# A change to a kernel

A Trainium2 kernel in Tile for eight cores. Each change is traced through the code before it is run; then its result is given, and at the end why.

## The inputs

From the reference program:

~~~python
D_MODEL = 1024
BATCH = 1
SEQ = 512
DEPTH = 1
GRID_W = 64
CTX_LEN = 256
EPS = 1e-6
NEG_INF = -1e30
NA_HEADS = 8
NA_HEAD_DIM = 64
NA_WIDTH = NA_HEADS * NA_HEAD_DIM
NA_WIN_ROWS = 8
NA_WIN_COLS = 16
ROPE_THETA = 10000.0
LRU_WIDTH = D_MODEL
LRU_BLOCKS = 8
LRU_BLOCK = LRU_WIDTH // LRU_BLOCKS
LRU_CONV = 4
LRU_C = 8.0
N_GROUPS = 4
EXPERTS_PER_GROUP = 8
N_EXPERTS = N_GROUPS * EXPERTS_PER_GROUP
TOP_K = 2
D_EXPERT = 512
MOE_BLOCK = 256
K_OFF = 0
V_OFF = K_OFF + NA_WIDTH
LX_OFF = V_OFF + NA_WIDTH
CTX_COLS = LX_OFF + LRU_WIDTH
Q_OFF = CTX_COLS
LG_OFF = Q_OFF + NA_WIDTH
GA_OFF = LG_OFF + LRU_WIDTH
GB_OFF = GA_OFF + D_MODEL
PROJ_COLS = GB_OFF + D_MODEL
kernel_name = 'hybrid_natten_rglru_hmoe_dit_block'
~~~

The reference program's inputs, by name, type and shape, before any split over the cores:

~~~text
x: bfloat16 [1, 512, 1024]
c: bfloat16 [1, 1024]
ctx: bfloat16 [1, 256, 1024]
c_ctx: bfloat16 [1024]
w_mod: bfloat16 [1, 1024, 6144]
b_mod: bfloat16 [1, 6144]
g_mix: bfloat16 [1, 1024]
g_ffn: bfloat16 [1, 1024]
w_in: bfloat16 [1, 1024, 5632]
rpb: bfloat16 [1, 8, 15, 31]
conv_w: bfloat16 [1, 4, 1024]
conv_b: bfloat16 [1, 1024]
lru_wa: bfloat16 [1, 2, 8, 128, 128]
lru_ba: bfloat16 [1, 2, 1024]
lru_wx: bfloat16 [1, 2, 8, 128, 128]
lru_bx: bfloat16 [1, 2, 1024]
lru_lambda: bfloat16 [1, 2, 1024]
w_up_attn: bfloat16 [1, 512, 1024]
w_up_lru: bfloat16 [1, 1024, 1024]
w_out: bfloat16 [1, 1024, 1024]
router_group_w: bfloat16 [1, 1024, 4]
router_group_b: bfloat16 [1, 4]
router_expert_w: bfloat16 [1, 1024, 32]
router_expert_b: bfloat16 [1, 32]
expert_w_gate: bfloat16 [1, 32, 1024, 512]
expert_w_up: bfloat16 [1, 32, 1024, 512]
expert_w_down: bfloat16 [1, 32, 512, 1024]
g_final: bfloat16 [1024]
~~~

## The kernel

This version passes the check below.

~~~python
from contextlib import ExitStack
import ml_dtypes
import numpy as np
from concourse import mybir
import concourse.bass as bass
from concourse.kernels.custom_comms.mesh import (
    tile_mesh_allgather_device,
    tile_mesh_alltoall_device,
)
BF = mybir.dt.bfloat16
F32 = mybir.dt.float32
F16 = mybir.dt.float16
I32 = mybir.dt.int32
ALU = mybir.AluOpType
ACT = mybir.ActivationFunctionType
AX = mybir.AxisListType
GROUPS = [list(range(8))]
EPS = 1e-6
C = 64
SHARE = {}
for _names in (
    ("xt", "gates", "erz"), ("wmod", "gx"), ("hT", "xs"),
    ("av", "w1_2"), ("a2", "w3_2"), ("ix", "ye"), ("mm", "w2_2"), ("uu", "w2_3"),
    ("wo0", "w1_3"), ("wo1", "w3_3"), ("early", "w2_1"), ("ea", "eh"), ("el", "part"), ("w3_0", "of"),
    ("junk0", "lg", "junk2"), ("junk1", "g2", "xo"), ("wKQ", "hs", "gxh", "xnT", "ye2"), ("wLX", "ysrc"), ("pe", "ez1"), ("gatei", "tg"), ("pT", "x2f", "xf"),
    ("wLG", "yT"), ("wGA", "x1h"), ("wGB", "tmpf"), ("wua", "hid"), ("gg", "wrf"), ("cs", "x2"),
    ("t12", "wul"), ("dg", "wrh"), ("bm", "wrg"), ("krot", "xh"), ("qrot", "zs"), ("mask", "wrl"), ("xlp", "olru"),
):
    for _n in _names:
        SHARE[_n] = _names[0]
def input_shard_spec():
    ax = ("core_a", "core_b", "hbm")
    return {
        "rpb": (None, ax, None, None),
        "conv_w": (None, None, ax),
        "conv_b": (None, ax),
        "lru_wa": (None, None, ax, None, None),
        "lru_wx": (None, None, ax, None, None),
        "lru_ba": (None, None, ax),
        "lru_bx": (None, None, ax),
        "lru_lambda": (None, None, ax),
        "w_up_attn": (None, None, ax),
        "w_up_lru": (None, None, ax),
    }
def _tables():
    t = np.arange(512)
    row, col = t % 8, t // 8
    inv = 10000.0 ** (-np.arange(16, dtype=np.float32) / 16)
    cs = np.zeros((128, 2, 512), np.float32)
    for part, scl in ((0, 1.0), (64, 0.125)):
        for half, pos in enumerate((row, col)):
            ang = inv[:, None].astype(np.float32) * pos[None, :].astype(np.float32)
            for s in range(2):
                o = part + half * 32 + s * 16
                cs[o:o + 16, 0] = np.cos(ang) * scl
                cs[o:o + 16, 1] = np.sin(ang) * (-scl if s == 0 else scl)
    cs = cs.reshape(128, 1024).astype(np.float16)
    mask = np.zeros((128, 3, 32, 8), np.float32)
    cl = 15 - np.arange(128) // 8
    for v, (i, base) in enumerate(((0, 0), (1, 8), (3, 32))):
        cq = 16 * i + cl
        st = np.clip(cq - 8, 0, 48)
        cp = base + np.arange(32)
        ok = (cp[None] >= st[:, None]) & (cp[None] < st[:, None] + 16)
        mask[:, v] = np.where(ok, 0.0, -1e30)[:, :, None]
    mask = mask.reshape(128, 768).astype(ml_dtypes.bfloat16)
    ident = np.eye(128, dtype=np.float32)
    tri = (np.arange(128)[:, None] < np.arange(128)[None, :]).astype(np.float32)
    swap = np.zeros((128, 128), np.float32)
    swap[np.arange(128), np.arange(128) ^ 16] = 1.0
    iota = np.tile(np.arange(1, 5 * C + 1, dtype=np.float32), (128, 1))
    off = np.tile(np.arange(4, dtype=np.float32) * C, (128, 4))
    iota = np.concatenate([iota, off + 1, 3 * C - off], 1)
    c16 = np.concatenate([ident, tri, np.ones((128, 128), np.float32), swap, iota], 1).astype(np.float16)
    return cs, mask, c16
def kernel(tc, ins, outs):
    nc = tc.nc
    pid = nc.partition_id()
    tile_t = pid // 2
    half = pid % 2
    cs_np, mask_np, c16_np = _tables()
    out = outs[0]
    V, A, P, T, S = nc.vector, nc.scalar, nc.gpsimd, nc.tensor, nc.sync
    def behind(ins_, *events):
        for ev in events:
            tc.add_manual_dep(ins_.ins, ev.ins.name, mybir.DependencyInfo(mybir.DependencyClass.Sync, mybir.DependencyReason.DATA), reason="pace")
        return ins_
    with ExitStack() as stack:
        sb = stack.enter_context(tc.sbuf_pool(name="sb", bufs=1))
        pp = stack.enter_context(tc.psum_pool(name="ps", bufs=8))
        dr = stack.enter_context(tc.tile_pool(name="dr", bufs=1, space=bass.MemoryType.DRAM))
        stack.enter_context(tc.manual_schedule())
        G8 = GROUPS
        cur = {}
        def open_block(outs_):
            if cur:
                cur["cm"].__exit__(None, None, None)
                cur.clear()
            if outs_:
                cur["cm"] = tc.collective(replica_groups=G8, shared_outs=outs_, sems=len(outs_))
                cur["cc"] = cur["cm"].__enter__()
                cur["n"] = 0
        def send(dst, src, **kw):
            cc = cur["cc"]
            sem = cc.sems[cur["n"]]
            cur["n"] += 1
            inc = cc.remote_dma_broadcast_einops(dst, src, remote_sem=sem, **kw)
            cc.wait_inc(sem, inc, acquire=[dst])
        def gather_(dst, src):
            send(dst, src, repeat="R p c -> S p R c")
        def a2a_(dst, src):
            send(dst, src, rearrange="R P S F -> S P R F")
        def t_(name, shape, dt):
            return sb.tile(shape, dt, name=name, tag=SHARE.get(name, name))
        def ps_(shape, dt=F32):
            return pp.tile(shape, dt, name="ps", tag="ps")
        PACE = [5.0]
        chain = []
        gate = []
        def ld(out_, in_, cost=0.8):
            d = S.dma_start(out=out_, in_=in_)
            if gate:
                behind(d, gate.pop())
            total = 0.0
            for prev, c_ in reversed(chain):
                total += c_
                if total > PACE[0]:
                    behind(d, prev)
                    break
            chain.append((d, cost))
            return d
        nhalf = t_("nhalf", [128, 8], F32)
        V.memset(nhalf[:], -0.5)
        onesf = t_("onesf", [1, 128], F32)
        V.memset(onesf[:], 1.0)
        warm = t_("warm", [128, 1], F32)
        A.activation(warm[:], nhalf[:, 0:1], ACT.Tanh)
        cT = t_("cT", [128, 8, 2], BF)
        ld(cT[:, :, 0], ins["c"][0].rearrange("(k p) -> p k", p=128), 0.45)
        ld(cT[:, :, 1], ins["c_ctx"].rearrange("(k p) -> p k", p=128), 0.45)
        lam = t_("lam", [128, 2], BF)
        ld(lam[:], ins["lru_lambda"][0].rearrange("d p -> p d"), 0.11)
        wmod = t_("wmod", [128, 6144], BF)
        wm1 = wmod[:, 0:2048].rearrange("p (k f) -> p k f", k=8)
        wm2 = wmod[:, 2048:6144].rearrange("p (k f) -> p k f", k=8)
        xt = t_("xt", [128, 6, 1024], BF)
        ld(xt[:, 0], ins["x"][0, 0:128, :])
        ld(wm1, ins["w_mod"][0][:, bass.ds(pid * 256, 256)].rearrange("(k p) f -> p k f", p=128), 1.6)
        b1 = t_("b1", [128, 2], BF)
        ld(b1[:], ins["b_mod"][0][bass.ds(pid * 256, 256)].rearrange("(k p) -> p k", p=128), 0.11)
        c16 = t_("c16", [128, 512 + 5 * C + 32], F16)
        tab16 = nc.inline_tensor(c16_np, name="tab_c16")
        for t in range(1, 4):
            ld(xt[:, t], ins["x"][0, t * 128:(t + 1) * 128, :])
            if t == 1:
                ld(c16[:, 0:128], tab16[:, 0:128], 0.2)
        ident, tri, ones, swap, iota = c16[:, 0:128], c16[:, 128:256], c16[:, 256:384], c16[:, 384:512], c16[:, 512:512 + C]
        iota5, off1, off5 = c16[:, 512:512 + 5 * C], c16[:, 512 + 5 * C:528 + 5 * C], c16[:, 528 + 5 * C:544 + 5 * C]
        gmix = t_("gmix", [128, 8], BF)
        ld(gmix[:], ins["g_mix"][0].rearrange("(k p) -> p k", p=128), 0.45)
        xlp = t_("xlp", [128, 515], F16)
        xcp = t_("xcp", [128, 259], F16)
        P.memset(xlp[:, 0:2], 0.0)
        P.memset(xlp[:, 514:515], 0.0)
        P.memset(xcp[:, 0:2], 0.0)
        P.memset(xcp[:, 258:259], 0.0)
        cf = t_("cf", [128, 16], F32)
        cth = t_("cth", [128, 16], F32)
        chi = t_("chi", [128, 8, 2], F16)
        clo = t_("clo", [128, 8, 2], F16)
        cTf = cT[:].rearrange("p a b -> p (a b)")
        A.activation(cth[:], cTf, ACT.Tanh, scale=0.5)
        V.tensor_scalar(out=cth[:], in0=cth[:], scalar1=0.5, scalar2=0.5, op0=ALU.mult, op1=ALU.add)
        V.tensor_tensor(out=cf[:], in0=cth[:], in1=cTf, op=ALU.mult)
        chf, clf = chi[:].rearrange("p a b -> p (a b)"), clo[:].rearrange("p a b -> p (a b)")
        V.tensor_copy(chf, cf[:])
        V.tensor_sub(clf, cf[:], chf)
        sp_m = t_("sp_m", [128, 2], F32)
        lab = t_("lab", [128, 2], F32)
        m_neg = t_("m_neg", [128, 2], F32)
        V.tensor_scalar(out=sp_m[:], in0=lam[:], scalar1=-1.0, scalar2=0.0, op0=ALU.mult, op1=ALU.max)
        V.scalar_tensor_tensor(out=lab[:], in0=lam[:], scalar=-1.0, in1=lam[:], op0=ALU.mult, op1=ALU.min)
        A.activation(lab[:], lab[:], ACT.Exp)
        A.activation(lab[:], lab[:], ACT.Ln, bias=1.0)
        def modmm(w, nchunk, ncol):
            pm = ps_([128, nchunk, ncol])
            for j in range(nchunk):
                for k in range(8):
                    for s, cc in enumerate((chi, clo)):
                        T.matmul(pm[:, j, :], lhsT=w[:, k, j * 128:(j + 1) * 128], rhs=cc[:, k, 0:ncol],
                                 start=(k == 0 and s == 0), stop=(k == 7 and s == 1))
            return pm
        def fill(n, lhsT=None, rhs=None):
            pf = ps_([128, 512])
            for _ in range(n):
                T.matmul(pf[:], lhsT=ident if lhsT is None else lhsT, rhs=c16[:, 0:512] if rhs is None else rhs, start=True, stop=True)
        pm1 = modmm(wm1, 2, 2)
        fill(6, wmod[:, 0:128], wmod[:, 0:512])
        m1 = t_("m1", [128, 2, 2], F32)
        m1_ = V.tensor_tensor(out=m1[:], in0=pm1[:], in1=b1[:].unsqueeze(2).broadcast_to([128, 2, 2]), op=ALU.add)
        e1 = t_("e1", [128, 8, 4], F32)
        e2 = t_("e2", [128, 8, 4], F32)
        ea = t_("ea", [64, 8, 512], F16)
        el = t_("el", [128, 8, 512], F16)
        open_block([e1[:], e2[:], ea[:], el[:]])
        gather_(e1[:], m1[:].rearrange("p a b -> p (a b)"))
        w_in = ins["w_in"][0]
        def win(dst, off, n):
            ld(dst, w_in[:, bass.ds(pid * n + off, n)].rearrange("(k p) f -> p k f", p=128), 0.73 * n / 64)
        wKQ = t_("wKQ", [128, 8, 128], BF)
        wV = t_("wV", [128, 8, 64], BF)
        wLX = t_("wLX", [128, 8, 128], BF)
        gate.append(m1_)
        for t in range(2):
            ld(xt[:, 4 + t], ins["ctx"][0, t * 128:(t + 1) * 128, :])
        win(wLX[:], 1024, 128)
        ld(c16[:, 128:], tab16[:, 128:], 0.5)
        rd = dr.tile([15, 93], BF, name="rd")
        ld(rd[:].rearrange("a (n c) -> a n c", n=3), ins["rpb"][0, 0].unsqueeze(1).broadcast_to([15, 3, 31]), 0.02)
        cw = t_("cw", [128, 4], BF)
        ld(cw[:], ins["conv_w"][0].rearrange("d p -> p d"), 0.2)
        win(wKQ[:, :, 0:64], 0, 64)
        win(wKQ[:, :, 64:128], 2048, 64)
        cb = t_("cb", [128, 1], BF)
        ld(cb[:], ins["conv_b"][0].rearrange("(p o) -> p o", o=1), 0.1)
        bax = t_("bax", [128, 4], BF)
        ld(bax[:, 0:2], ins["lru_ba"][0].rearrange("d p -> p d"), 0.1)
        ld(bax[:, 2:4], ins["lru_bx"][0].rearrange("d p -> p d"), 0.1)
        wax = t_("wax", [128, 4, 128], BF)
        ld(wax[:, 0:2], ins["lru_wa"][0, :, 0].rearrange("d c o -> c d o"), 0.36)
        ld(wax[:, 2:4], ins["lru_wx"][0, :, 0].rearrange("d c o -> c d o"), 0.36)
        cs = t_("cs", [128, 2, 512], F16)
        ld(cs[:].rearrange("p a b -> p (a b)"), nc.inline_tensor(cs_np, name="tab_cs")[:, :])
        win(wV[:], 512, 64)
        toep = t_("toep", [128, 8, 93], BF)
        rdap = rd[:]
        ld(toep[:].rearrange("p a b -> p (a b)")[:, 0:699], bass.AP(rdap.tensor, rdap.offset + 15, [[1, 16], [93, 8], [1, 699]]), 0.52)
        mask = t_("mask", [128, 3, 32, 8], BF)
        ld(mask[:].rearrange("p a b c -> p (a b c)"), nc.inline_tensor(mask_np, name="tab_mask")[:, :], 0.6)
        ld(wm2, ins["w_mod"][0][:, bass.ds(pid * 512 + 2048, 512)].rearrange("(k p) f -> p k f", p=128), 3.1)
        b2 = t_("b2", [128, 4], BF)
        ld(b2[:], ins["b_mod"][0][bass.ds(pid * 512 + 2048, 512)].rearrange("(k p) -> p k", p=128), 0.2)
        wLG = t_("wLG", [128, 8, 128], BF)
        wGA = t_("wGA", [128, 8, 128], BF)
        wGB = t_("wGB", [128, 8, 128], BF)
        win(wLG[:], 2560, 128)
        win(wGA[:], 3584, 128)
        win(wGB[:], 4608, 128)
        w1, w3, w2 = [None] * 4, [None] * 4, [None] * 4
        def load13(e, parts=range(4)):
            if w1[e] is None:
                w1[e] = t_("w1_%d" % e, [128, 8, 512], BF)
                w3[e] = t_("w3_%d" % e, [128, 8, 512], BF)
            for h in parts:
                for w, nm in ((w1[e], "expert_w_gate"), (w3[e], "expert_w_up")):
                    ld(w[:, 2 * h:2 * h + 2], ins[nm][0, bass.ds(pid + 8 * e, 1), h * 256:(h + 1) * 256].rearrange("o (k p) f -> p (o k) f", p=128))
        def load2(e):
            w2[e] = t_("w2_%d" % e, [128, 4, 1024], BF)
            for h in range(4):
                ld(w2[e][:, h], ins["expert_w_down"][0, bass.ds(pid + 8 * e, 1), h * 128:(h + 1) * 128].rearrange("o p f -> p (o f)"))
        load13(0)
        wos = [t_("wo%d" % n, [128, 4, 1024], BF) for n in range(2)]
        for q in range(4):
            ld(wos[q // 4][:, q % 4], ins["w_out"][0][q * 128:(q + 1) * 128])
        wua = t_("wua", [128, 8, 128], BF)[0:64]
        ld(wua, ins["w_up_attn"][0].rearrange("(k p) f -> p k f", p=64), 0.73)
        gffn = t_("gffn", [128, 8], BF)
        ld(gffn[:], ins["g_ffn"][0].rearrange("(k p) -> p k", p=128), 0.45)
        wr = t_("wr", [128, 8, 36], BF)
        ld(wr[:, :, 0:4], ins["router_group_w"][0].rearrange("(k p) f -> p k f", p=128), 0.45)
        ld(wr[:, :, 4:36], ins["router_expert_w"][0].rearrange("(k p) f -> p k f", p=128), 0.45)
        rb = t_("rb", [1, 36], BF)
        ld(rb[:, 0:4], ins["router_group_b"][:, :], 0.02)
        ld(rb[:, 4:36], ins["router_expert_b"][:, :], 0.02)
        gf = t_("gf", [128, 512], BF)
        ld(gf[:], ins["g_final"][bass.ds(half * 512, 512)].unsqueeze(0).broadcast_to([128, 512]), 0.36)
        ss = t_("ss", [128, 6], F32)
        rstd = t_("rstd", [128, 6], F32)
        msq = t_("msq", [128, 6], F32)
        dg = t_("dg", [128, 6, 128], F16)
        def sq(t, eng):
            junk = t_("junk%d" % eng, [128, 1024], F16)
            if eng == 0:
                A.activation(junk[:], xt[:, t], ACT.Square, accum_out=ss[:, t:t + 1])
            else:
                V.scalar_tensor_tensor(out=junk[:], in0=xt[:, t], scalar=1.0, in1=xt[:, t], op0=ALU.mult, op1=ALU.mult, accum_out=ss[:, t:t + 1])
        def ms_(t, n=1):
            V.tensor_scalar(out=msq[:, t:t + n], in0=ss[:, t:t + n], scalar1=1.0 / 1024, scalar2=EPS, op0=ALU.mult, op1=ALU.add)
            P.tensor_tensor(out=rstd[:, t:t + n], in0=msq[:, t:t + n], in1=nhalf[:, 0:n], op=ALU.pow)
        def dg_(t):
            V.tensor_scalar(out=dg[:, t], in0=ident, scalar1=rstd[:, t:t + 1], scalar2=None, op0=ALU.mult)
        pts = [ps_([128, 8, 64]) for k in range(7)]
        def tr(t, ks):
            for k in ks:
                T.matmul(pts[k][:].rearrange("p r c -> p (r c)")[:, t * 128:(t + 1) * 128], lhsT=xt[:, t, k * 128:(k + 1) * 128], rhs=dg[:, t], start=True, stop=True)
        sq(0, 0)
        ms_(0)
        sq(1, 1)
        dg_(0)
        tr(0, range(7))
        ms_(1)
        sq(2, 0)
        sq(3, 1)
        dg_(1)
        tr(1, range(7))
        pts.append(ps_([128, 8, 64]))
        tr(0, (7,))
        tr(1, (7,))
        ms_(2, 2)
        dg_(2)
        dg_(3)
        for k in range(8):
            tr(2, (k,))
            tr(3, (k,))
        V.tensor_add(sp_m[:], sp_m[:], lab[:])
        V.tensor_scalar(out=m_neg[:], in0=sp_m[:], scalar1=-4.0, scalar2=None, op0=ALU.mult)
        A.activation(warm[:], nhalf[:, 0:1], ACT.Tanh)
        sq(4, 0)
        sq(5, 0)
        early = t_("early", [128, 4096], F16)
        hh = early[:, 0:1536].rearrange("p (d c) -> p d c", d=2)
        xcv, kq, qpl = early[:, 1536:2304], early[:, 2304:2816], early[0:64, 2816:3328]
        diag = early[:, 3328:3840].rearrange("p (j c) -> p j c", j=4)
        hT = t_("hT", [128, 8, 768], F16)
        e1v = e1[:].rearrange("p r (j c) -> p (r j) c", c=2)
        G1 = t_("G1", [128, 8, 2], F32)
        V.scalar_tensor_tensor(out=G1[:], in0=e1v[:, 8:16, :], scalar=1.0, in1=gmix[:].unsqueeze(2).broadcast_to([128, 8, 2]), op0=ALU.add, op1=ALU.mult)
        def evac(n, dst, src, g, b):
            if n % 2 == 0:
                V.tensor_scalar(out=dst, in0=src, scalar1=g, scalar2=b, op0=ALU.mult, op1=ALU.add)
            else:
                A.activation(dst, src, ACT.Identity, scale=g, bias=b)
        pLX = ps_([128, 8, 64])
        def lx(k):
            T.matmul(pLX[:], lhsT=wLX[:, k, :], rhs=hT[:, k, 0:512].rearrange("p (c r) -> p r c", r=8), start=k == 0, stop=k == 7)
        def ctx_tr(k2):
            pc = ps_([128, 2, 2, 128])
            for kk in range(2):
                for t in range(2):
                    T.matmul(pc[:, kk, t], lhsT=xt[:, 4 + t, (2 * k2 + kk) * 128:(2 * k2 + kk + 1) * 128], rhs=dg[:, 4 + t], start=True, stop=True)
            return pc
        def ctx_evac(k2, pc):
            for kk in range(2):
                k = 2 * k2 + kk
                evac(k, hT[:, k, 512:768], pc[:, kk].rearrange("p t c -> p (t c)"), G1[:, k, 1:2], e1v[:, k, 1:2])
        cpcs = []
        for k in range(8):
            evac(0 if k in (0, 1, 3, 5) else 1, hT[:, k, 0:512].rearrange("p (c r) -> p r c", r=8), pts[k][:], G1[:, k, 0:1], e1v[:, k, 0:1])
            if k == 0:
                ms_(4, 2)
            if k == 1:
                dg_(4)
                dg_(5)
            lx(k)
            if k in (3, 5, 6, 7):
                cpcs.append(ctx_tr(len(cpcs)))
        pLX = pLX[:].rearrange("p r c -> p (r c)")
        A.activation(xlp[:, 2:514], pLX, ACT.Copy)
        ctx_evac(0, cpcs[0])
        ctx_evac(1, cpcs[1])
        ctx_evac(2, cpcs[2])
        ctx_evac(3, cpcs[3])
        for j in range(4):
            P.tensor_scalar(out=diag[:, j], in0=ident, scalar1=cw[:, j:j + 1], scalar2=None, op0=ALU.mult)
        baxh = t_("baxh", [128, 4], F32)
        P.tensor_scalar(out=baxh[:], in0=bax[:], scalar1=0.5, scalar2=None, op0=ALU.mult)
        base = (0, 8, 24, 32)
        def proj(w, m, lo, hi, natural=False):
            p_ = ps_([m, 8, 64] if natural else [m, hi - lo])
            for k in range(8):
                rhs = hT[:, k, lo:hi]
                if natural:
                    rhs = rhs.rearrange("p (c r) -> p r c", r=8)
                T.matmul(p_[:], lhsT=w[:, k, :], rhs=rhs, start=k == 0, stop=k == 7)
            return p_[:].rearrange("p r c -> p (r c)") if natural else p_[:]
        gates = t_("gates", [128, 2, 768], F32)
        gatei = t_("gatei", [128, 2, 768], F16)
        def gate_lat(gp):
            dst = (gates, gatei)[gp]
            for d in range(2):
                pg_ = ps_([128, 512])
                T.matmul(pg_[:], lhsT=wax[:, 2 * gp + d], rhs=xcv[:, 0:512], start=True, stop=True)
                A.activation(dst[:, d, 0:512], pg_[:], ACT.Tanh, scale=0.5, bias=baxh[:, 2 * gp + d:2 * gp + d + 1])
        def gate_ctx(gp):
            dst = (gates, gatei)[gp]
            pgc = ps_([128, 2, 256])
            for d in range(2):
                T.matmul(pgc[:, d], lhsT=wax[:, 2 * gp + d], rhs=xcv[:, 512:768], start=True, stop=True)
            for d in range(2):
                A.activation(dst[:, d, 512:768], pgc[:, d], ACT.Tanh, scale=0.5, bias=baxh[:, 2 * gp + d:2 * gp + d + 1])
        pKQ_ = ps_([128, 512])
        pKQ = pKQ_[:]
        def kqmm(ks):
            for k in ks:
                T.matmul(pKQ, lhsT=wKQ[:, k, :], rhs=hT[:, k, 0:512], start=k == 0, stop=k == 7)
        kqmm((0, 1))
        pcv = ps_([128, 512])
        for j in range(4):
            T.matmul(pcv[:], lhsT=diag[:, j], rhs=xlp[:, j:j + 512], start=j == 0, stop=j == 3)
        V.tensor_scalar(out=xcv[:, 0:512], in0=pcv[:], scalar1=cb[:, 0:1], scalar2=None, op0=ALU.add)
        pLXc = proj(wLX, 128, 512, 768)
        A.activation(xcp[:, 2:258], pLXc, ACT.Copy)
        bm = t_("bm", [128, 3, 32, 8], BF)
        for v, w0 in enumerate((16, 8, 0)):
            P.tensor_tensor(out=bm[:, v], in0=toep[:, :, w0:w0 + 32].rearrange("p r c -> p c r"), in1=mask[:, v], op=ALU.add)
        gate_lat(0)
        gate_lat(1)
        pcc = ps_([128, 256])
        for j in range(4):
            T.matmul(pcc[:], lhsT=diag[:, j], rhs=xcp[:, j:j + 256], start=j == 0, stop=j == 3)
        V.tensor_scalar(out=xcv[:, 512:768], in0=pcc[:], scalar1=cb[:, 0:1], scalar2=None, op0=ALU.add)
        kqmm((2, 3, 4))
        gate_ctx(0)
        gate_ctx(1)
        kqmm((5, 6, 7))
        A.activation(kq, pKQ, ACT.Copy)
        P.tensor_scalar(out=qpl[:, ::-1], in0=kq[64:128], scalar1=0.125, scalar2=None, op0=ALU.mult)
        av = t_("av", [128, 2, 768], F32)
        a2 = t_("a2", [128, 2, 768], F32)
        mm = t_("mm", [128, 2, 768], F16)
        ix = t_("ix", [128, 2, 768], F16)
        uu = t_("uu", [128, 2, 768], F16)
        for d in range(2):
            A.activation(av[:, d], gates[:, d], ACT.Exp, scale=m_neg[:, d:d + 1], bias=m_neg[:, d:d + 1])
        def ix_(d):
            V.scalar_tensor_tensor(out=ix[:, d], in0=gatei[:, d], scalar=1.0, in1=xcv, op0=ALU.add, op1=ALU.mult)
        t12 = t_("t12", [128, 2, 512], F16)
        krot = t_("krot", [64, 512], F16)
        qrot = t_("qrot", [64, 512], F16)
        ix_(0)
        V.tensor_tensor(out=t12[:, 0], in0=kq, in1=cs[:, 0], op=ALU.mult)
        pKc = ps_([64, 256])
        for k in range(8):
            T.matmul(pKc[:], lhsT=wKQ[:, k, 0:64], rhs=hT[:, k, 512:768], start=k == 0, stop=k == 7)
        pSW = ps_([128, 512])
        T.matmul(pSW[:], lhsT=swap, rhs=kq, start=True, stop=True)
        V.tensor_tensor(out=t12[:, 1], in0=pSW[:], in1=cs[:, 1], op=ALU.mult)
        V.tensor_tensor(out=a2[:, 0], in0=av[:, 0], in1=av[:, 0], op=ALU.mult)
        P.tensor_tensor(out=a2[:, 1], in0=av[:, 1], in1=av[:, 1], op=ALU.mult)
        V.tensor_tensor(out=krot[:], in0=t12[0:64, 0], in1=t12[0:64, 1], op=ALU.add)
        V.tensor_tensor(out=qrot[:, ::-1], in0=t12[64:128, 0], in1=t12[64:128, 1], op=ALU.add)
        kc = t_("kc", [64, 256], F16)
        V.tensor_copy(kc[:], pKc[:])
        ix_(1)
        pLG = proj(wLG, 128, 0, 512, True)
        for d in range(2):
            A.activation(mm[:, d], a2[:, d], ACT.Sqrt, scale=-1.0, bias=1.0)
        lg = t_("lg", [128, 512], F32)
        A.activation(lg[:], pLG, ACT.Copy, scale=0.5)
        scs = []
        sume = t_("sume", [128, 4], F32)
        nmx = t_("nmx", [128, 4], F32)
        pe = t_("pe", [128, 4, 512], F16)
        pT = t_("pT", [128, 4, 4, 128], F16)
        for i in range(4):
            sc = ps_([128, 512])
            scs.append(sc)
            b8 = base[i] * 8
            T.matmul(sc[:, 256:512], lhsT=qpl[:, 384 - 128 * i:512 - 128 * i], rhs=kc[:], start=True, stop=True)
            T.matmul(sc[:, 0:256], lhsT=qrot[:, 384 - 128 * i:512 - 128 * i], rhs=krot[:, b8:b8 + 256], start=True, stop=False)
            T.matmul(sc[:, 0:256], lhsT=ident, rhs=bm[:, (0, 1, 1, 2)[i]].rearrange("p c r -> p (c r)"), start=False, stop=True)
        def rowmax(i):
            V.tensor_reduce(out=nmx[:, i:i + 1], in_=scs[i][:], axis=AX.X, op=ALU.max, negate=True)
        def uu_(d):
            V.tensor_tensor(out=uu[:, d], in0=mm[:, d], in1=ix[:, d], op=ALU.mult)
        wul = t_("wul", [128, 8, 128], BF)
        ld(wul[:], ins["w_up_lru"][0].rearrange("(k p) f -> p k f", p=128), 1.46)
        g2 = t_("g2", [128, 512], F32)
        rowmax(0)
        rowmax(1)
        uu_(0)
        V.tensor_tensor_scan(hh[:, 0, 512:768], av[:, 0, 512:768], uu[:, 0, 512:768], 0.0, ALU.mult, ALU.add)
        rowmax(2)
        V.tensor_tensor_scan(hh[:, 0, 0:512], av[:, 0, 0:512], uu[:, 0, 0:512], hh[:, 0, 767:768], ALU.mult, ALU.add)
        rowmax(3)
        uu_(1)
        V.tensor_tensor_scan(hh[:, 1, 512:768][:, ::-1], av[:, 1, 512:768][:, ::-1], uu[:, 1, 512:768][:, ::-1], 0.0, ALU.mult, ALU.add)
        V.tensor_tensor_scan(hh[:, 1, 0:512][:, ::-1], av[:, 1, 0:512][:, ::-1], uu[:, 1, 0:512][:, ::-1], hh[:, 1, 512:513], ALU.mult, ALU.add)
        for i in range(4):
            A.activation(pe[:, i], scs[i][:], ACT.Exp, bias=nmx[:, i:i + 1], accum_out=sume[:, i:i + 1])
        P.tensor_tensor(out=g2[:], in0=lg[:], in1=lg[:], op=ALU.mult)
        P.tensor_scalar(out=g2[:], in0=g2[:], scalar1=8 * 0.044715, scalar2=2.0, op0=ALU.mult, op1=ALU.add)
        P.tensor_tensor(out=g2[:], in0=g2[:], in1=lg[:], op=ALU.mult)
        A.activation(g2[:], g2[:], ACT.Tanh, scale=0.7978845608028654)
        vv = t_("vv", [128, 9, 64], F16)
        pV = ps_([128, 7, 64])
        for j in range(7):
            for k in range(8):
                T.matmul(pV[:, j], lhsT=hT[:, k, 64 * j:64 * j + 128], rhs=wV[:, k], start=k == 0, stop=k == 7)
        pVc = ps_([128, 2, 64])
        for j in range(2):
            for k in range(8):
                T.matmul(pVc[:, j], lhsT=hT[:, k, 512 + 128 * j:640 + 128 * j], rhs=wV[:, k], start=k == 0, stop=k == 7)
        A.activation(vv[:, 0:7], pV[:], ACT.Copy)
        A.activation(vv[:, 7:9], pVc[:], ACT.Copy)
        def ptr(i):
            ppt = ps_([128, 4, 128], F16)
            for g in range(4):
                T.transpose(ppt[:, g], pe[:, i, g * 128:(g + 1) * 128], ident)
            return ppt
        for i in range(2):
            A.activation(pT[:, i], ptr(i)[:], ACT.Copy)
        pm2 = modmm(wm2, 4, 1)
        m2 = t_("m2", [128, 4], F32)
        V.tensor_tensor(out=m2[:], in0=pm2[:].rearrange("p a b -> p (a b)"), in1=b2[:], op=ALU.add)
        gather_(e2[:], m2[:])
        ppts = [ptr(2), ptr(3)]
        A.activation(pT[:, 2], ppts[0][:], ACT.Copy)
        tg = t_("tg", [128, 2, 512], F16)
        tm_ = t_("x2f", [128, 2, 512], F32)
        pGA = proj(wGA, 128, 0, 512, True)
        hs = t_("hs", [128, 512], F16)
        V.tensor_tensor(out=hs[:], in0=hh[:, 0, 0:512], in1=hh[:, 1, 0:512], op=ALU.add)
        gg = t_("gg", [128, 512], F16)
        V.scalar_tensor_tensor(out=gg[:], in0=g2[:], scalar=1.0, in1=lg[:], op0=ALU.add, op1=ALU.mult)
        olru = t_("olru", [128, 512], F16)
        V.scalar_tensor_tensor(out=olru[:], in0=hs[:], scalar=0.5, in1=gg[:], op0=ALU.mult, op1=ALU.mult)
        gather_(el[:], olru[:])
        V.tensor_copy(pT[:, 3], ppts[1][:])
        V.reciprocal(sume[:], sume[:])
        po = ps_([128, 4, 64])
        for i in range(4):
            j0 = base[i] // 8
            for g in range(4):
                T.matmul(po[:, i], lhsT=pT[:, i, g], rhs=vv[:, (j0 + 2 * g) if g < 2 else (5 + g)], start=g == 0, stop=g == 3)
        on = t_("on", [128, 4, 64], F16)
        V.tensor_tensor(out=on[:], in0=po[:], in1=sume[:].unsqueeze(2).broadcast_to([128, 4, 64]), op=ALU.mult)
        pGB = proj(wGB, 128, 0, 512, True)
        pot = ps_([64, 4, 128], F16)
        for i in range(4):
            T.transpose(pot[:, i], on[:, i], ident)
        oatt = t_("oatt", [64, 512], F16)
        oatt_ = A.activation(oatt[:].rearrange("p (r i c) -> p i c r", r=8, i=4), pot[:, :, ::-1].rearrange("p i (c r) -> p i c r", c=16), ACT.Copy)
        gather_(ea[:], oatt[:])
        A.activation(tg[:, 0], pGA, ACT.Tanh, scale=0.5)
        A.activation(tg[:, 1], pGB, ACT.Tanh, scale=0.5)
        gate.append(oatt_)
        for q in range(4, 8):
            ld(wos[q // 4][:, q % 4], ins["w_out"][0][q * 128:(q + 1) * 128])
        xo = t_("xo", [128, 1024], BF)
        ld(xo[:], ins["x"][0, bass.ds(tile_t * 128, 128), :])
        load13(1, (0,))
        e2v = e2[:].rearrange("p r j -> p (r j)")
        eb = t_("eb", [128, 12], F32)
        ehi = t_("ehi", [128, 12], F16)
        elo = t_("elo", [128, 12], F16)
        V.tensor_copy(eb[:, 0:8], e2v[:, 0:8])
        V.tensor_copy(eb[:, 8:12], e2v[:, bass.ds(half * 4 + 24, 4)])
        V.tensor_copy(ehi[:], eb[:])
        V.tensor_sub(elo[:], eb[:], ehi[:])
        gx = t_("gx", [128, 512], F32)
        gxh = t_("gxh", [128, 2, 512], F16)
        for n in range(3):
            pr = ps_([128, 512])
            for j in range(4):
                for s, ev in enumerate((ehi, elo)):
                    T.matmul(pr[:, j * 128:(j + 1) * 128], lhsT=ev[:, 4 * n + j:4 * n + j + 1].broadcast_to([128, 128]), rhs=ident, start=s == 0, stop=s == 1)
            A.activation(gxh[:, n] if n < 2 else gx[:], pr[:], ACT.Copy, scale=0.5 if n < 2 else 1.0)
        ga1, ga2h = gxh[:].rearrange("p a b -> p (a b)"), gx[:]
        def gain(r):
            V.tensor_tensor(out=wos[r // 4][:, r % 4], in0=wos[r // 4][:, r % 4], in1=ga1, op=ALU.mult)
        G2 = t_("G2", [128, 8], F32)
        S2 = e2v[:, 8:16]
        V.scalar_tensor_tensor(out=G2[:], in0=e2v[:, 16:24], scalar=1.0, in1=gffn[:], op0=ALU.add, op1=ALU.mult)
        wrf = t_("wrf", [128, 8, 36], F32)
        wrg = t_("wrg", [128, 8, 36], F32)
        wrh = t_("wrh", [128, 8, 36], F16)
        wrl = t_("wrl", [128, 8, 36], F16)
        V.tensor_copy(wrf[:], wr[:])
        V.tensor_tensor(out=wrg[:], in0=wrf[:], in1=G2[:].unsqueeze(2).broadcast_to([128, 8, 36]), op=ALU.mult)
        V.tensor_copy(wrh[:], wrg[:])
        V.tensor_sub(wrl[:], wrg[:], wrh[:])
        pA = ps_([128, 512])
        pB = ps_([128, 512])
        for r in range(8):
            T.matmul(pB[:], lhsT=wul[:, r], rhs=el[:, r], start=r == 0, stop=r == 7)
        gain(0)
        gain(1)
        V.scalar_tensor_tensor(out=tm_[:, 1], in0=tg[:, 1], scalar=1.0, in1=pB[:], op0=ALU.add, op1=ALU.mult)
        gain(2)
        gain(3)
        for hf in range(2):
            for r in range(8):
                T.matmul(pA[:, hf * 256:hf * 256 + 256], lhsT=wua[:, r], rhs=ea[:, r, hf * 256:hf * 256 + 256], start=r == 0, stop=r == 7)
        yT = t_("yT", [128, 8, 128], F16)
        eh = t_("eh", [128, 8, 512], F16)
        eg = t_("eg", [128, 8, 4], F32)
        open_block([yT[:], eh[:], eg[:]])
        ysrc = t_("ysrc", [128, 4, 2, 128], F16)
        tgv = tm_[:].rearrange("p n (t c) -> p n t c", t=4)
        for hf in range(2):
            c2, t2 = slice(hf * 256, hf * 256 + 256), slice(2 * hf, 2 * hf + 2)
            V.scalar_tensor_tensor(out=tm_[:, 0, c2], in0=tg[:, 0, c2], scalar=1.0, in1=pA[:, c2], op0=ALU.add, op1=ALU.mult)
            V.tensor_tensor(out=ysrc[:, t2, 0, :], in0=tgv[:, 0, t2], in1=tgv[:, 1, t2], op=ALU.add)
            A.activation(ysrc[:, t2, 1, :], ysrc[:, t2, 0, :], ACT.Copy)
        pb = ps_([1, 36])
        for k in range(8):
            T.matmul(pb[:], lhsT=S2[:, k:k + 1], rhs=wrf[:, k, :], start=k == 0, stop=k == 7)
        rbias = t_("rbias", [1, 36], F32)
        V.tensor_tensor(out=rbias[:], in0=pb[:], in1=rb[:], op=ALU.add)
        prb = ps_([128, 36])
        T.matmul(prb[:], lhsT=onesf[:], rhs=rbias[:], start=True, stop=True)
        rbb = t_("rbb", [128, 36], F32)
        V.tensor_copy(rbb[:], prb[:])
        fill(4)
        for r in range(4, 8):
            gain(r)
        a2a_(yT[:], ysrc[:].rearrange("p t d c -> p (t d) c"))
        x1h = t_("x1h", [128, 1024], F16)
        ssx = t_("ssx", [128, 4], F32)
        junk2 = t_("junk2", [128, 1024], F16)
        xnT = t_("xnT", [128, 8, 128], F16)
        pxs = []
        for hf in range(2):
            sl = slice(hf * 512, (hf + 1) * 512)
            px = ps_([128, 512])
            pxs.append(px)
            T.matmul(px[:], lhsT=ident, rhs=xo[:, sl], start=True, stop=False)
        for hf in range(2):
            sl = slice(hf * 512, (hf + 1) * 512)
            px = pxs[hf]
            for r in range(8):
                y_ = T.matmul(px[:], lhsT=yT[:, r], rhs=wos[r // 4][:, r % 4, sl], start=False, stop=r == 7)
                if hf == r == 0:
                    gate.append(y_)
                    load2(0)
                    load13(1, (1,))
            V.tensor_copy(x1h[:, sl], px[:])
            A.activation(junk2[:, sl], px[:], ACT.Square, accum_out=ssx[:, hf:hf + 1])
        V.tensor_tensor(out=ssx[:, 2:3], in0=ssx[:, 0:1], in1=ssx[:, 1:2], op=ALU.add)
        V.tensor_scalar(out=ssx[:, 2:3], in0=ssx[:, 2:3], scalar1=1.0 / 1024, scalar2=EPS, op0=ALU.mult, op1=ALU.add)
        P.tensor_tensor(out=ssx[:, 3:4], in0=ssx[:, 2:3], in1=nhalf[:, 0:1], op=ALU.pow)
        rs1 = ssx[:, 3:4]
        xh = t_("xh", [128, 512], F16)
        pxt = ps_([128, 8, 128], F16)
        for k in range(8):
            T.transpose(pxt[:, k], x1h[:, k * 128:(k + 1) * 128], ident)
        A.activation(xnT[:, 4:8], pxt[:, 4:8], ACT.Copy)
        V.tensor_copy(xnT[:, 0:4], pxt[:, 0:4])
        V.tensor_scalar(out=xh[:], in0=x1h[:, bass.ds(half * 512, 512)], scalar1=rs1, scalar2=None, op0=ALU.mult)
        gather_(eh[:], xh[:])
        pl = ps_([128, 36])
        for k in range(8):
            T.matmul(pl[:], lhsT=xnT[:, k], rhs=wrh[:, k], start=k == 0, stop=False)
            T.matmul(pl[:], lhsT=xnT[:, k], rhs=wrl[:, k], start=False, stop=k == 7)
        L = t_("L", [128, 36], F32)
        V.scalar_tensor_tensor(out=L[:], in0=pl[:], scalar=rs1, in1=rbb[:], op0=ALU.mult, op1=ALU.add)
        rt = t_("rt", [128, 8], F32)
        m8 = t_("m8", [128, 8], F32)
        pen = t_("pen", [128, 4], F32)
        ex = t_("ex", [128, 32], F32)
        V.tensor_reduce(out=rt[:, 0:1], in_=L[:, 0:4], axis=AX.X, op=ALU.max, negate=True)
        A.activation(pen[:], L[:, 0:4], ACT.Exp, bias=rt[:, 0:1], accum_out=rt[:, 1:2])
        pen2 = t_("pen2", [128, 4], F32)
        V.tensor_scalar(out=pen2[:], in0=L[:, 0:4], scalar1=rt[:, 0:1], scalar2=0.0, op0=ALU.add, op1=ALU.is_lt)
        Lm = t_("Lm", [128, 4, 8], F32)
        V.scalar_tensor_tensor(out=Lm[:], in0=pen2[:].unsqueeze(2).broadcast_to([128, 4, 8]), scalar=-1e30,
                               in1=L[:, 4:36].rearrange("p (g e) -> p g e", g=4), op0=ALU.mult, op1=ALU.add)
        Lf = Lm[:].rearrange("p g e -> p (g e)")
        V.max(m8[:], Lf)
        V.tensor_scalar(out=rt[:, 2:3], in0=m8[:, 0:1], scalar1=-1.0, scalar2=None, op0=ALU.mult)
        A.activation(ex[:], Lf, ACT.Exp, bias=rt[:, 2:3])
        V.scalar_tensor_tensor(out=ex[:], in0=Lf, scalar=m8[:, 1:2], in1=ex[:], op0=ALU.is_ge, op1=ALU.mult, accum_out=rt[:, 3:4])
        V.tensor_tensor(out=rt[:, 4:5], in0=rt[:, 1:2], in1=rt[:, 3:4], op=ALU.mult)
        V.reciprocal(rt[:, 5:6], rt[:, 4:5])
        gat = t_("gat", [128, 8, 4], F32)
        gat_ = V.tensor_scalar(out=gat[:].rearrange("p j g -> p g j"), in0=ex[:].rearrange("p (g j) -> p g j", g=4), scalar1=rt[:, 5:6], scalar2=None, op0=ALU.mult)
        a2a_(eg[:], gat[:])
        gate.append(gat_)
        load13(1, (2, 3))
        load13(2)
        load2(1)
        load2(2)
        load13(3)
        load2(3)
        fill(14)
        erz = t_("erz", [128, 6160], BF)
        er = erz[:, 0:4096].rearrange("p (q r c) -> p q r c", q=2, r=8)
        ez0 = erz[:, 4096:6160].rearrange("p (r c) -> p r c", r=8)
        ez1 = t_("ez1", [128, 8, 258], BF)
        ezs = [ez0, ez1[:]]
        egv = eg[:].rearrange("p (t d) e -> p t d e", d=2)[:, :, 0, :]
        gh = t_("gh", [128, 4, 4], F16)
        mk = t_("mk", [128, 4, 4], F16)
        V.tensor_scalar(out=mk[:], in0=egv, scalar1=0.0, scalar2=None, op0=ALU.is_gt)
        P.tensor_copy(gh[:], egv)
        prk = ps_([128, 4, 4])
        T.matmul(prk[:], lhsT=tri, rhs=mk[:], start=True, stop=False)
        for t in range(3):
            T.matmul(prk[:, t + 1:4], lhsT=ones, rhs=mk[:, t:t + 1].broadcast_to([128, 3 - t, 4]), start=False, stop=t == 2)
        slots = t_("slots", [128, 2, 16], F32)
        slot = t_("slot", [128, 4], F32)
        prkf, mkf = prk[:].rearrange("p t e -> p (t e)"), mk[:].rearrange("p t e -> p (t e)")
        V.scalar_tensor_tensor(out=slots[:, 0], in0=prkf, scalar=C - 0.5, in1=off5, op0=ALU.is_gt, op1=ALU.mult)
        V.tensor_tensor(out=slots[:, 1], in0=prkf, in1=off1, op=ALU.add)
        V.tensor_tensor(out=slots[:, 0], in0=slots[:, 0], in1=slots[:, 1], op=ALU.add)
        V.tensor_tensor(out=slots[:, 0], in0=slots[:, 0], in1=mkf, op=ALU.mult)
        V.tensor_reduce(out=slot[:], in_=slots[:, 0].rearrange("p (t e) -> p t e", t=4), axis=AX.X, op=ALU.add)
        rk = t_("rk", [128, 16], F16)
        def ranks():
            V.scalar_tensor_tensor(out=rk[:], in0=prk[:].rearrange("p t e -> p (t e)"), scalar=1.0, in1=mk[:].rearrange("p t e -> p (t e)"), op0=ALU.add, op1=ALU.mult)
        pcn = ps_([1, 4])
        for t in range(4):
            T.matmul(pcn[:], lhsT=ones[:, 0:1], rhs=mk[:, t], start=t == 0, stop=t == 3)
        cw_ = t_("cw_", [1, 4], F32)
        cq_ = t_("cq_", [1, 8], F32)
        cnti = t_("cnti", [1, 2], I32)
        def count():
            V.tensor_reduce(out=cq_[:, 0:1], in_=pcn[:], axis=AX.X, op=ALU.max)
            V.tensor_scalar(out=cw_[:], in0=pcn[:], scalar1=C + 0.5, scalar2=None, op0=ALU.is_gt)
            V.tensor_reduce(out=cq_[:, 1:2], in_=cw_[:], axis=AX.X, op=ALU.add)
            V.tensor_tensor(out=cw_[:], in0=cw_[:], in1=iota[0:1, 0:4], op=ALU.mult)
            V.tensor_reduce(out=cq_[:, 2:3], in_=cw_[:], axis=AX.X, op=ALU.add)
            V.tensor_scalar(out=cq_[:, 3:4], in0=cq_[:, 0:1], scalar1=2 * C + 0.5, scalar2=10.0, op0=ALU.is_gt, op1=ALU.mult)
            V.tensor_scalar(out=cq_[:, 4:5], in0=cq_[:, 1:2], scalar1=1.5, scalar2=10.0, op0=ALU.is_gt, op1=ALU.mult)
            V.scalar_tensor_tensor(out=cq_[:, 5:6], in0=cq_[:, 3:4], scalar=cq_[:, 4:5], in1=cq_[:, 2:3], op0=ALU.add, op1=ALU.add)
            V.tensor_scalar(out=cq_[:, 5:6], in0=cq_[:, 5:6], scalar1=5.0, scalar2=None, op0=ALU.min)
            V.tensor_copy(cnti[:, 0:1], cq_[:, 5:6])
            V.tensor_copy(cnti[:, 1:2], cq_[:, 0:1])
        part = t_("part", [128, 2, 8, 256], BF)
        open_block([er[:, 0], er[:, 1], ez0, ez1[:]])
        ehv = eh[:].rearrange("p (t h) c -> p t (h c)", h=2)
        xs = t_("xs", [128, 6144], F16)
        sel = xs[:, 0:1280].rearrange("p (t s) -> p t s", t=4)
        sT = xs[:, 1280:2304].rearrange("p (j c) -> p j c", j=2)
        xg5 = xs[:, 2304:4864].rearrange("p (k w s) -> p k w s", k=8, w=5)
        sT2 = xs[:, 4864:5376]
        P.memset(sT2[C:128], 0.0)
        hid2 = xs[:, 5376:5888].rearrange("p (c s) -> p c s", c=4)
        gs = t_("gs", [C, 5], F32)
        hid = t_("hid", [128, 2, 4, C], F16)
        tmp = t_("tmpf", [128, 2, 4, C], F32)
        ye = t_("ye", [128, 2, 1024], F16)
        xf = t_("xf", [128, 1024], F32)
        tmp2 = xf[:, 0:512].rearrange("p (c s) -> p c s", c=4)
        ye2 = t_("ye2", [128, 1024], F16)
        P.memset(ye2[C:128], 0.0)
        ghs = t_("ghs", [128, 4], F16)
        def dispatch(rk_, after_sel=None, between=None):
            extra = after_sel is not None
            for t in range(4):
                if extra:
                    V.tensor_scalar(out=sel[:, t], in0=iota5, scalar1=slot[:, t:t + 1], scalar2=None, op0=ALU.is_equal)
                else:
                    V.tensor_tensor(out=sel[:, t, 0:4 * C].rearrange("p (e c) -> p e c", e=4), in0=iota.unsqueeze(1).broadcast_to([128, 4, C]),
                                    in1=rk_[:, 4 * t:4 * t + 4].unsqueeze(2).broadcast_to([128, 4, C]), op=ALU.is_equal)
            if extra:
                ranks()
            if extra:
                fill(3)
            psts = [ps_([128, 512], F16) for _ in range(2)]
            for t in range(4):
                for j in range(2):
                    T.transpose(psts[j][:, t * 128:(t + 1) * 128], sel[:, t, j * 128:(j + 1) * 128], ident)
            V.tensor_copy(sT[:, 0], psts[0][:])
            A.activation(sT[:, 1], psts[1][:], ACT.Copy)
            pgs = ps_([C, 5])
            for e_ in range(5 if extra else 4):
                for t in range(4):
                    T.matmul(pgs[:, e_:e_ + 1], lhsT=sel[:, t, e_ * C:(e_ + 1) * C], rhs=gh[:, t, e_:e_ + 1] if e_ < 4 else ghs[:, t:t + 1], start=t == 0, stop=t == 3)
            if extra:
                pst = ps_([C, 512], F16)
                for t in range(4):
                    T.transpose(pst[:, t * 128:(t + 1) * 128], sel[:, t, 4 * C:5 * C], ident)
                A.activation(sT2[0:C], pst[:], ACT.Copy)
            nw = 5 if extra else 4
            V.tensor_scalar(out=gs[:, 0:nw], in0=pgs[:, 0:nw], scalar1=0.5, scalar2=None, op0=ALU.mult)
            if extra:
                after_sel()
            for k in range(8):
                if k == 4 and between:
                    between()
                pg = ps_([128, nw * C])
                for t in range(4):
                    T.matmul(pg[:], lhsT=ehv[:, t, k * 128:(k + 1) * 128], rhs=sel[:, t, 0:nw * C], start=t == 0, stop=t == 3)
                evac(k, xg5[:, k, 0:nw].rearrange("p w s -> p (w s)"), pg[:], G2[:, k:k + 1], S2[:, k:k + 1])
        def up(e, n, wide=False):
            if wide:
                pps = [ps_([128, 4, 2, C]) for _ in range(2)]
                pa_, pb_ = pps[0][:].rearrange("p c w s -> p c (w s)"), pps[1][:].rearrange("p c w s -> p c (w s)")
                tm, hd = tmp2, hid2
            else:
                pp13 = ps_([128, 2, 4, C])
                pa_, pb_ = pp13[:, 0], pp13[:, 1]
                tm, hd = tmp[:, n % 2], hid[:, n % 2]
            for m, w in enumerate((w1, w3)):
                for c in range(4):
                    for k in range(8):
                        if wide:
                            T.matmul(pps[m][:, c], lhsT=w[e][:, k, c * 128:(c + 1) * 128], rhs=xg5[:, k, e::4 - e], start=k == 0, stop=k == 7)
                        else:
                            T.matmul(pp13[:, m, c], lhsT=w[e][:, k, c * 128:(c + 1) * 128], rhs=xg5[:, k, e], start=k == 0, stop=k == 7)
            A.activation(tm, pa_, ACT.Tanh, scale=0.5)
            V.scalar_tensor_tensor(out=tm, in0=tm, scalar=1.0, in1=pa_, op0=ALU.add, op1=ALU.mult)
            V.tensor_tensor(out=hd, in0=tm, in1=pb_, op=ALU.mult)
        def down(e, n, wide=False):
            hd = hid2 if wide else hid[:, n % 2]
            p0 = (e % 2) * C
            for hf in range(2):
                sl = slice(hf * 512, (hf + 1) * 512)
                py = ps_([2 * C if wide else C, 512])
                for c in range(4):
                    T.matmul(py[:], lhsT=hd[:, c], rhs=w2[e][:, c, sl], start=c == 0, stop=c == 3)
                if hf == 0 or wide:
                    A.activation(ye[p0:p0 + C, e // 2, sl], py[0:C], ACT.Copy, scale=gs[:, e:e + 1])
                else:
                    V.tensor_scalar(out=ye[p0:p0 + C, e // 2, sl], in0=py[0:C], scalar1=gs[:, e:e + 1], scalar2=None, op0=ALU.mult)
                if wide:
                    V.tensor_scalar(out=ye2[0:C, sl], in0=py[C:2 * C], scalar1=gs[:, 4:5], scalar2=None, op0=ALU.mult)
        def scatter(first, wide=False):
            for q in range(2):
                for t in range(4):
                    po_ = ps_([128, 2, 256])
                    for hf in range(2):
                        c0 = hf * 512 + q * 256
                        for j in range(2):
                            T.matmul(po_[:, hf], lhsT=sT[:, j, t * 128:(t + 1) * 128], rhs=ye[:, j, c0:c0 + 256], start=j == 0, stop=j == 1 and not wide)
                        if wide:
                            T.matmul(po_[:, hf], lhsT=sT2[:, t * 128:(t + 1) * 128], rhs=ye2[:, c0:c0 + 256], start=False, stop=True)
                    dst = part[:, q, 2 * t:2 * t + 2]
                    if not first:
                        V.tensor_tensor(out=dst, in0=po_[:], in1=dst, op=ALU.add)
                    elif t % 2 == 0:
                        V.tensor_copy(dst, po_[:])
                    else:
                        A.activation(dst, po_[:], ACT.Copy)
        def experts(order, wide=None, first=True):
            up(order[0], 0)
            for n in range(1, 4):
                up(order[n], n, order[n] == wide)
                down(order[n - 1], n - 1)
            down(order[3], 3, order[3] == wide)
            scatter(first, wide is not None)
        arm = []
        def choose():
            arm.append(nc.values_load(cnti[0:1, 0:1], min_val=0, max_val=5))
        with nc.allow_low_precision("at most one term is not zero"):
            V.tensor_reduce(out=ghs[:], in_=gh[:], axis=AX.X, op=ALU.add)
        dispatch(rk[:], count, choose)
        for a_ in tc.Switch(arm[0], 6):
            if a_ < 5:
                order = [e for e in range(4) if e != a_ - 1] + [a_ - 1] * (a_ > 0)
                experts(order, a_ - 1 if a_ else None)
            else:
                most = nc.values_load(cnti[0:1, 1:2], min_val=0, max_val=512)
                rks = t_("rks", [128, 16], F16)
                V.tensor_scalar(out=rks[:], in0=rk[:], scalar1=float(C), scalar2=None, op0=ALU.add)
                V.memset(part[:], 0.0)
                with tc.For_i(0, (most + (C - 1)) // C, 1):
                    V.tensor_scalar(out=rks[:], in0=rks[:], scalar1=-float(C), scalar2=None, op0=ALU.add)
                    dispatch(rks[:])
                    experts(range(4), None, False)
        x2 = t_("x2", [128, 512], F32)
        zs = t_("zs", [128, 2, 258], BF)
        ssz = t_("ssz", [128, 2], F32)
        for q in range(2):
            a2a_(er[:, q], part[:, q])
        for q in range(2):
            sl = slice(q * 256, (q + 1) * 256)
            pz = ps_([128, 256])
            for r in range(8):
                T.matmul(pz[:], lhsT=ident, rhs=er[:, q, r], start=r == 0, stop=r == 7)
            V.tensor_tensor(out=x2[:, sl], in0=ga2h[:, sl], in1=pz[:], op=ALU.mult)
            V.tensor_tensor(out=x2[:, sl], in0=x1h[:, bass.ds(half * 512 + q * 256, 256)], in1=x2[:, sl], op=ALU.add)
            A.activation(junk2[:, sl], x2[:, sl], ACT.Square, accum_out=ssz[:, q:q + 1])
            V.tensor_tensor(out=zs[:, q, 0:256], in0=x2[:, sl], in1=gf[:, sl], op=ALU.mult)
            V.tensor_copy(zs[:, q, 256:257], ssz[:, q:q + 1])
            V.tensor_sub(zs[:, q, 257:258], ssz[:, q:q + 1], zs[:, q, 256:257])
            gather_(ezs[q], zs[:, q])
        open_block([])
        sz = t_("sz", [128, 2, 8], F32)
        for q in range(2):
            V.tensor_tensor(out=sz[:, q], in0=ezs[q][:, :, 256], in1=ezs[q][:, :, 257], op=ALU.add)
        rf = t_("rf", [128, 4], F32)
        V.tensor_reduce(out=rf[:], in_=sz[:].rearrange("p q (t h) -> p t q h", h=2), axis=AX.XY, op=ALU.add)
        V.tensor_scalar(out=rf[:], in0=rf[:], scalar1=1.0 / 1024, scalar2=EPS, op0=ALU.mult, op1=ALU.add)
        rf2 = t_("rf2", [128, 4], F32)
        of = t_("of", [128, 4, 2, 2, 256], BF)
        P.tensor_tensor(out=rf2[:], in0=rf[:], in1=nhalf[:, 0:4], op=ALU.pow)
        for t in range(4):
            for q in range(2):
                src, dst = ezs[q][:, 2 * t:2 * t + 2, 0:256], of[:, t, :, q]
                if t == 3:
                    A.activation(dst, src, ACT.Copy, scale=rf2[:, t:t + 1])
                else:
                    V.tensor_scalar(out=dst, in0=src, scalar1=rf2[:, t:t + 1], scalar2=None, op0=ALU.mult)
            S.dma_start(out=out[0, t * 128:(t + 1) * 128, :], in_=of[:, t].rearrange("p a b c -> p (a b c)"))
~~~

## The check

Each version is built for the chip and then run in the instruction-level simulator with its race detector on. The run must end, and the outputs must be finite and agree with the reference within bounds. A version can fail by a data race, a semaphore race, a deadlock, NaN or inf, wrong values, a read of memory that it has not written, or a refusal by the build. The simulator fills memory that was never written with NaN and refuses most reads of bytes that still belong to an earlier tile. Tile gives a tile its slot at its first write; tiles of one tag take their slots in the order in which the code first writes them, while other ready work may be reordered; a deadlock over slots is found when the kernel is built.

## Change 1, to the kernel above

~~~diff
--- before.py
+++ after.py
@@ -852,27 +852,37 @@
                     experts(range(4), None, False)
         x2 = t_("x2", [128, 512], F32)
         zs = t_("zs", [128, 2, 258], BF)
-        ssz = t_("ssz", [128, 2], F32)
         for q in range(2):
             a2a_(er[:, q], part[:, q])
+        zsum = [zs[:, q, 256:258].bitcast(F32) for q in range(2)]
+        esum = [ezs[q][:, :, 256:258].bitcast(F32) for q in range(2)]
+        sls = [slice(q * 256, (q + 1) * 256) for q in range(2)]
+        pzs = []
         for q in range(2):
-            sl = slice(q * 256, (q + 1) * 256)
             pz = ps_([128, 256])
+            pzs.append(pz)
             for r in range(8):
                 T.matmul(pz[:], lhsT=ident, rhs=er[:, q, r], start=r == 0, stop=r == 7)
-            V.tensor_tensor(out=x2[:, sl], in0=ga2h[:, sl], in1=pz[:], op=ALU.mult)
-            V.tensor_tensor(out=x2[:, sl], in0=x1h[:, bass.ds(half * 512 + q * 256, 256)], in1=x2[:, sl], op=ALU.add)
-            A.activation(junk2[:, sl], x2[:, sl], ACT.Square, accum_out=ssz[:, q:q + 1])
-            V.tensor_tensor(out=zs[:, q, 0:256], in0=x2[:, sl], in1=gf[:, sl], op=ALU.mult)
-            V.tensor_copy(zs[:, q, 256:257], ssz[:, q:q + 1])
-            V.tensor_sub(zs[:, q, 257:258], ssz[:, q:q + 1], zs[:, q, 256:257])
-            gather_(ezs[q], zs[:, q])
+        def gated(q):
+            V.tensor_tensor(out=x2[:, sls[q]], in0=ga2h[:, sls[q]], in1=pzs[q][:], op=ALU.mult)
+        def resid(q):
+            V.tensor_tensor(out=x2[:, sls[q]], in0=x1h[:, bass.ds(half * 512 + q * 256, 256)], in1=x2[:, sls[q]], op=ALU.add)
+            A.activation(junk2[:, sls[q]], x2[:, sls[q]], ACT.Square, accum_out=zsum[q])
+        def scaled(q):
+            V.tensor_tensor(out=zs[:, q, 0:256], in0=x2[:, sls[q]], in1=gf[:, sls[q]], op=ALU.mult)
+            gather_(ezs[q].bitcast(mybir.dt.uint16), zs[:, q].bitcast(mybir.dt.uint16))
+        gated(0)
+        resid(0)
+        gated(1)
+        scaled(0)
+        resid(1)
+        scaled(1)
         open_block([])
-        sz = t_("sz", [128, 2, 8], F32)
+        rfq = t_("rfq", [128, 2, 4], F32)
+        rf = t_("rf", [128, 4], F32)
         for q in range(2):
-            V.tensor_tensor(out=sz[:, q], in0=ezs[q][:, :, 256], in1=ezs[q][:, :, 257], op=ALU.add)
-        rf = t_("rf", [128, 4], F32)
-        V.tensor_reduce(out=rf[:], in_=sz[:].rearrange("p q (t h) -> p t q h", h=2), axis=AX.XY, op=ALU.add)
+            V.tensor_tensor(out=rfq[:, q], in0=esum[q][:, 0::2, 0], in1=esum[q][:, 1::2, 0], op=ALU.add)
+        V.tensor_tensor(out=rf[:], in0=rfq[:, 0], in1=rfq[:, 1], op=ALU.add)
         V.tensor_scalar(out=rf[:], in0=rf[:], scalar1=1.0 / 1024, scalar2=EPS, op0=ALU.mult, op1=ALU.add)
         rf2 = t_("rf2", [128, 4], F32)
         of = t_("of", [128, 4, 2, 2, 256], BF)
~~~

### Trace

1. Diff, in order.
 - `ssz` (128×2 F32) goes.
 - `zsum[q]` is a 4-byte F32 view of columns 256:258 of `zs[:, q]`. `esum[q]` is the same view of the gathered `ezs[q]`, shape [128, 8, 1].
 - Both `pz` PSUM tiles are now filled before any evacuation, and `pzs` keeps them.
 - The vector and scalar work is split into `gated`, `resid` and `scaled`, called in the order g0, r0, g1, s0, r1, s1.
 - ScalarE writes the square sum straight into `zs` through `accum_out=zsum[q]`. The two hi/lo vector instructions go.
 - The gather moves uint16 views of `ezs[q]` and `zs[:, q]`.
 - `sz` and the XY reduce go. `rfq` (128×2×4 F32) comes, with two strided adds and one final add into `rf`.

2. Alignment of the F32 views. `zs` is [128, 2, 258] BF, so a row is 516 elements or 1032 bytes. For q=0 the pair starts at byte 512. For q=1 it starts at (258+256)·2 = 1028. Both divide by 4 (128 and 257). `ez0` starts at element 4096 of `erz`, byte 8192. Its r blocks step 516 bytes, and the pair of block r sits at 8192 + 516r + 512: r=0 gives 8704, r=3 gives 10252, r=7 gives 12316, all multiples of 4. The partition row is 6160·2 = 12320 bytes, 3080 words. `ez1` has a row of 8·258·2 = 4128 bytes, 1032 words, with pairs at 512 + 516r. The Trainium skill's SBUF page requires an operand to start at a multiple of its element size. Every view meets that, and every outer step (258 → 129 words) is whole. The last axis of each view is two adjacent BF elements, so it folds into one F32.

3. Does every byte that the gather sends have a writer? For q=0, `V.tensor_tensor(out=zs[:, q, 0:256], ...)` writes bytes 0 to 511. The activation with `accum_out=zsum[q]` writes bytes 512 to 515. For q=1 the pair lands at 516 to 1027 and 1028 to 1031. The whole 258-element slice is covered. The gather follows both in program order: resid(0) then scaled(0), resid(1) then scaled(1). The source `zs[:, q].bitcast(uint16)` spans all 258 elements of the same tile, so the tracked reads overlap both writers. Tile then makes the DMA wait on ScalarE as well as VectorE. The removed `tensor_copy` and `tensor_sub` used to carry the ScalarE dependence through VectorE. That dependence is now direct, on the bytes of `zs` itself.

4. Do the two engines collide on `zs`? While the gather of q=0 reads bytes 0 to 515, resid(1) writes 1028 to 1031 and scaled(1) writes 516 to 1027. The ranges are disjoint. Within one q, V writes 0:256 and A writes 256:258, also disjoint.

5. First write of `zs`. Its tag is `qrot`, whose earlier tile is the rotated query. That tile was last read by the score matmuls, long before. The first writer of `zs` changes from VectorE to ScalarE (`zsum[0]`). The tag still has only `qrot` and then `zs` in that order, so the slot claim waits on the same release and no cycle forms.

6. PSUM. `pp` has 8 slots of one bank each. Two `pz` tiles of 128×256 F32 (1 KiB per partition) take two banks. Earlier `ps` tiles in the expert stage are all evacuated in `scatter`. The first `pz` is read by gated(0) while TensorE may still write the second. These are different tiles and therefore different banks, so no collision arises. Each group starts with `start=r == 0` and ends at r=7 in its own bank, so neither clears the other's bits.

7. Could delaying the ez0 send behind gated(1) hang the eight cores? gated(1) needs pz1, which needs `er[:, 1]` from every peer. Each peer sends both `er` slices from `part` before any `ez` work, through `for q in range(2): a2a_(er[:, q], part[:, q])`. No `er` send depends on an `ez` arrival, so there is no cross-core cycle.

8. Semaphore use. The block opens four shared outputs with `sems=len(outs_)` = 4. Sends consume index 0 (er0), 1 (er1), 2 (ez0), 3 (ez1), in that order both before and after. One gather per semaphore remains, so no shared count appears.

9. Arrival side. `cc.wait_inc(sem, inc, acquire=[dst])` now acquires the uint16 view of `ezs[q]`. Readers use two other views: BF for columns 0:256 and F32 for 256:258. Do they fall within the acquired range? The uint16 view has the same 2-byte element size, so its offset, steps and count equal the BF view's: 8 blocks of 258. The F32 pairs lie at the end of each block. If overlap follows the tile's bytes, all readers are ordered. The printed lines show no other rule.

10. Why uint16 matters. The low half of an F32 read as bf16 may be any bit pattern, NaN included. The transfer carries raw 2-byte integers on both ends, with equal dtypes, so no cast occurs. No later instruction reads columns 256:258 as BF: `of` reads `0:256` and `rfq` reads F32.

11. Arithmetic of `rf`. `esum[q][:, 0::2, 0]` picks r = 0, 2, 4, 6 and `1::2` picks r = 1, 3, 5, 7, each [128, 4]. Entry t adds r = 2t and 2t+1, which are the two halves of token tile t, as the old `(t h)` rearrange did. Adding `rfq[:, 0]` and `rfq[:, 1]` adds q. The result is four sums of 256 squares, 1024 in all, and the scale 1/1024 still fits. For t=3 the blocks are 6 and 7, inside 8. The sum is now full F32 rather than hi plus lo, so precision does not fall.

12. `x2` and operand legality. gated(1) writes columns 256:512 while resid(0) and scaled(0) use 0:256. Each tensor_tensor has at most one PSUM input (`pzs[q]`). All operands start at partition 0. `accum_out` is F32 [128, 1], as before. VectorE same-engine reads after writes (gated then resid, `rfq` then `rf`) are ordered by Tile's generated waits.

13. Names and space. `rfq` is new and takes its own tag of 32 bytes, written in both q rows before `rf` reads them. `ssz` and `sz` free 8 + 64 bytes of data. No removed name is used later.

14. Weighing. The riskiest access is the gather of a `zs` whose tail is written by ScalarE through another dtype. The full-width source slice `zs[:, q]` and the writers named in step 3 close it, given overlap tracked on the tile. No step found a fault that must occur, and the remaining doubt is how the builder treats the bitcast views in the collective. The forecast is that the version passes.

Verdict before the run: it passes the check (chance of passing: 80 in 100).

### Result

The version passed the check.

## Why change 1 passed

A near version produced NaN or inf:

~~~text
concourse.bass_interp.WorkerFailure: Worker process crashed during simulation: 1 (exit code 1), 2 (exit code 1), 3 (exit code 1), 4 (exit code 1), 5 (exit code 1), 6 (exit code 1), 7 (exit code 1)
Worker 1 raised bass_rust.NonfiniteError: zs_3632 has 1 nan elements, 0.0030281007751937986%
(The other workers' errors are in this exception's `raised`, and on stderr.)
~~~

From that version to this one:

~~~diff
--- before.py
+++ after.py
@@ -871,5 +871,5 @@
         def scaled(q):
             V.tensor_tensor(out=zs[:, q, 0:256], in0=x2[:, sls[q]], in1=gf[:, sls[q]], op=ALU.mult)
-            gather_(ezs[q], zs[:, q])
+            gather_(ezs[q].bitcast(mybir.dt.uint16), zs[:, q].bitcast(mybir.dt.uint16))
         gated(0)
         resid(0)
~~~

The weak place is the tail of `zs`. `accum_out=zsum[q]` writes an F32 sum over the two BF columns 256:258, so column 256 holds the sum's low 16 bits. As bf16 those bits are arbitrary: an all-ones exponent field with a nonzero fraction is a NaN, though the F32 sum is finite.

The near version differs in one line, `gather_(ezs[q], zs[:, q])`, which sends those bytes as BF. Its message, `zs_3632 has 1 nan elements, 0.0030281007751937986%`, is 1 element in 33024, and 128·258 = 33024 is exactly one slice `zs[:, q]`. So the NaN was seen in the BF view of the gather's source. It is a low half: the version that passed writes the same bytes and its outputs are finite, so columns 0:256 and the F32 sums are finite, and the high half of a finite F32 is a finite bf16. The rule that decides is read from the message together with the pass of the integer view: the simulator tests a float-typed operand for finite values.

The line that keeps this version right is `gather_(ezs[q].bitcast(mybir.dt.uint16), zs[:, q].bitcast(mybir.dt.uint16))`. Two-byte integers have no NaN, both ends have one dtype, and the bytes arrive unchanged. The receiver reads columns 256:258 only through the F32 view `esum`, and `of` reads `0:256`.

In the kernel before the change the two columns held a rounded bf16 sum and its remainder, both real bf16 values. That the near version's copy would carry the same bytes harmlessly on a chip is likely, not run.

The trace in hindsight. Step 10 decided it: "The low half of an F32 read as bf16 may be any bit pattern, NaN included", closed by the uint16 views on both ends and the F32 readers. Step 14 named the right access, the gather of `zs`, but closed it by the coverage of the writers in step 3, not by the dtype of the view, although the near version's gather has the same coverage and fails.

Step 6 is false in "Earlier `ps` tiles in the expert stage are all evacuated in `scatter`". Only `po_` is evacuated there; `pp13` or `pps` are read in `up`, `py` in `down`, and `psts`, `pgs`, `pst` and `pg` in `dispatch`.

Step 9 rested on a guess that `acquire=[dst]` covers the BF and F32 views of the same bytes, and step 14 left open how the builder treats the bitcast views. For the build and the simulator the pass settles the second, and the first for the F32 views; the BF readers (`of`) also take `rf2`, which comes behind both F32 reads, so the pass alone does not test their half.

To carry over. When F32 bits are packed into columns of a bf16 tile, check the dtype of every view that moves or reads those columns: a bf16 view can show the simulator a NaN in the low half, while an integer view on both ends carries the bytes.
